# A change to a kernel

A Trainium2 kernel in raw Bass. Each change is traced through the code before it is run; then its result is given, and at the end why.

## The inputs

From the reference program:

~~~python
D_MODEL = 1024
BATCH = 1
SEQ = 512
DEPTH = 1
RWKV_HEADS = 8
RWKV_HEAD_DIM = 64
RWKV_WIDTH = RWKV_HEADS * RWKV_HEAD_DIM
DECAY_LORA = 32
ICLR_LORA = 32
VRES_LORA = 32
GATE_LORA = 96
SGU_GROUPS = 4
SGU_WIDTH = 256
SGU_CHUNK = 128
CONV_WIDTH = 256
CONV_KERNEL = 31
N_BRANCHES = 3
OFF_R = 0
OFF_K = OFF_R + RWKV_WIDTH
OFF_V = OFF_K + RWKV_WIDTH
OFF_WL = OFF_V + RWKV_WIDTH
OFF_AL = OFF_WL + DECAY_LORA
OFF_GL = OFF_AL + ICLR_LORA
RWKV_COLS = OFF_GL + GATE_LORA
OFF_SGU = RWKV_COLS
OFF_CONV = OFF_SGU + 2 * SGU_WIDTH
OFF_GATE = OFF_CONV + 2 * CONV_WIDTH
IN_COLS = OFF_GATE + N_BRANCHES * D_MODEL
OFF_VRES = IN_COLS
N_EXPERTS = 32
N_GROUPS = 4
EXPERTS_PER_GROUP = N_EXPERTS // N_GROUPS
TOP_K = 2
D_EXPERT = 512
EXPERT_BLOCK = 256
ALPHA = (2 * DEPTH) ** 0.25
BETA = (8 * DEPTH) ** -0.25
LN_EPS = 1e-5
GN_EPS = 64e-5
kernel_name = 'hybrid_rwkv7_sgu_conformer_grouped_moe'
~~~

The reference program's inputs, by name, type and shape:

~~~text
x: float32 [1, 512, 1024]
w_in_first: float32 [1024, 5792]
w_in_rest: float32 [0, 1024, 5824]
rwkv_mu: float32 [1, 1696]
rwkv_mu_vres: float32 [0, 32]
rwkv_w0: float32 [1, 512]
rwkv_w_up: float32 [1, 32, 512]
rwkv_a0: float32 [1, 512]
rwkv_a_up: float32 [1, 32, 512]
rwkv_g_up: float32 [1, 96, 512]
rwkv_v0: float32 [0, 512]
rwkv_v_up: float32 [0, 32, 512]
rwkv_k_k: float32 [1, 512]
rwkv_k_a: float32 [1, 512]
rwkv_r_k: float32 [1, 8, 64]
rwkv_gn_g: float32 [1, 512]
rwkv_gn_b: float32 [1, 512]
rwkv_w_o: float32 [1, 512, 1024]
sgu_ln_g: float32 [1, 256]
sgu_ln_b: float32 [1, 256]
sgu_w: float32 [1, 4, 128, 128]
sgu_b: float32 [1, 4, 128]
sgu_w_o: float32 [1, 256, 1024]
conv_dw: float32 [1, 31, 256]
conv_db: float32 [1, 256]
conv_ln_g: float32 [1, 256]
conv_ln_b: float32 [1, 256]
conv_w_o: float32 [1, 256, 1024]
w_out: float32 [1, 1024, 1024]
ln1_g: float32 [1, 1024]
ln1_b: float32 [1, 1024]
router_w: float32 [1024, 32]
router_b: float32 [32]
moe_w_gate: float32 [1, 32, 1024, 512]
moe_w_up: float32 [1, 32, 1024, 512]
moe_w_down: float32 [1, 32, 512, 1024]
ln2_g: float32 [1, 1024]
ln2_b: float32 [1, 1024]
~~~

## The kernel

This version passes the check below. Parts that the changes do not touch are left out, as marked.

~~~python
from contextlib import ExitStack
import numpy as np
import concourse.bass as bass
from concourse import mybir
F32 = mybir.dt.float32
I32 = mybir.dt.int32
U32 = mybir.dt.uint32
ALU = mybir.AluOpType
ACT = mybir.ActivationFunctionType
AX_X = mybir.AxisListType.X
ADD, SUB, MUL, MAX = ALU.add, ALU.subtract, ALU.mult, ALU.max
P = 128
T, D = 512, 1024
KT = D // P
TT = T // P
HD = 64
RW = 512
HP = RW // P
LORA_W, LORA_A, LORA_G = 32, 32, 96
SGU = 256
# ... lines 21 to 26 left out
ALPHA = 2 ** 0.25
LN_EPS, GN_EPS = 1e-5, 64e-5
DECAY_SCALE = float(np.exp(-0.5))
N_EXP, GROUPS, TOPK, FE = 32, 4, 2, 512
PER_GROUP = N_EXP // GROUPS
SLOTS = 64
MORE = T * TOPK // SLOTS - 1
PASSES = N_EXP + MORE + 1
GU = KT * 2 * FE
WD = FE // P * D
# ... lines 37 to 42 stand in the diff
def constant_table():
    i, j = np.arange(P)[:, None], np.arange(P)[None, :]
    same64, same16 = i // 64 == j // 64, i // 16 == j // 16
    ic, jc = i % HD, np.arange(HD)[None, :]
    blocks = {
# ... lines 48 to 55 left out
        "ones": np.ones((P, P), bool),
        "earlier": i < j,
        "slot_iota": j % SLOTS + 0 * i,
# ... lines 59 to 65 stand in the diff
    at, parts = 0, []
    for name, b in blocks.items():
        CONSTS[name] = (at, b.shape[1])
# ... lines 69 to 71 left out
TABLE = constant_table()
FILL = {"prep": 13, "turned": 2, "scores": 5, "solve": 1, "chain": 1, "y": 1, "mean": 2, "var": 0}
EARLY_FILL = {"v_norm": 8, "conv_sum": 8, "conv_sq": 4, "conv_norm": 12}
CHUNKS = T // HD
GATE_TILES, EARLY = 3 * D // P, 4
# ... lines 77 to 112 left out
def program(nc, x_tok, xT, w_in, par, table, lora, rows, sgu_b, sgu_wT, w_o, w_out, router_w, zeros, w_gu, w_down, out):
    with ExitStack() as ctx:
        def sb(name, shape, dt=F32):
            return ctx.enter_context(nc.sbuf_tensor(name, shape, dt))
        def sem(name):
# ... lines 118 to 134 stand in the diff
            at, n = CONSTS[name]
            return const[:, at:at + n]
        def par_col(c):
            return par_sb[:, c:c + 1]
        CLG_S, GNG_S, EPS_CONV, EPS_GN = N_PAR, N_PAR + 2, N_PAR + 6, N_PAR + 7
        class Cut:
            def __init__(self, base):
                self.at = base
            def __call__(self, n, **split):
                v = arena[:, self.at:self.at + n]
                self.at += n
                assert self.at <= ARENA, self.at
                return v.rearrange(split["r"], **split["k"]) if split else v
        cut = Cut(0)
# ... lines 149 to 164 left out
        cut = Cut(0)
# ... lines 166 to 183 left out
        state = arena[:, 4 * T:6 * T].rearrange("p (c h n) -> p c h n", c=CHUNKS, h=2)
        y_, yc, ysq, yrs, yn = bT, kT, bH, kH, cum
        cut = Cut(0)
# ... lines 187 to 243 stand in the diff
        s_proj = sem("proj_done")
        s_projfree = sem("proj_read")
        s_rawfree = sem("raw_read")
# ... lines 247 to 251 left out
        s_convacc, s_convsum, s_convsq, s_convvar, s_convn = map(sem, ["conv_acc", "conv_sum", "conv_sq", "conv_var", "conv_norm"])
        s_convout = sem("conv_out_ready")
        s_vln, s_mix, s_sguout = map(sem, ["v_normed", "mixed_in_psum", "sgu_out_ready"])
        s_early = sem("early_done")
        s_vstat, s_vroot, s_convroot = map(sem, ["v_variance", "v_deviation", "conv_deviation"])
        s_norm, s_yroot, s_lnvar, s_lnroot = map(sem, ["kk_norm", "y_deviation", "ln_variance", "ln_deviation"])
        s_lora_in = sem("lora_in")
        s_lora, s_th = sem("lora_shifted"), sem("lora_activated")
        s_z, s_iclr, s_decay = map(sem, ["z_in_psum", "iclr_ready", "decay_ready"])
        s_sq, s_ss, s_pr, s_bs, s_ch = map(sem, ["kk_squared", "kk_norm_psum", "rk_product", "bonus_psum", "channels_ready"])
        s_v = sem("v_ready")
        s_tr, s_tma, s_tmd = map(sem, ["turned", "turned_out_act", "turned_out_dve"])
# ... lines 264 to 268 left out
        s_ymm, s_y, s_mu, s_yc, s_var, s_out = map(sem, ["y_psum", "y_out", "y_mean", "y_centred", "y_var", "pair_done"])
        s_wo = [sem(f"w_o_in{n}") for n in range(2)]
        s_wout, s_xtok = map(sem, ["w_out_in", "x_tok_in"])
# ... lines 272 to 290 stand in the diff
        @block.sync
        def _(sp):
            wv = w_in.rearrange("(k p) c -> p k c", p=P)
            for k in range(0, KT, 2):
                sp.dma_start(xT_sb[:, k:k + 2, :], xT[:, k:k + 2, :]).then_inc(s_x[k // 2], 16)
                for n in range(2):
                    sp.dma_start(ring[:, n, k:k + 2, :], wv[:, k:k + 2, TILES[n][0]:TILES[n][0] + P]).then_inc(s_x[k // 2], 16)
            for n, (c0, w) in enumerate(TILES):
                if n < 2:
                    continue
                if n >= RING:
                    sp.wait_ge(s_proj, phase_after(n - RING))
                sp.dma_start(ring[:, n % RING, :, 0:w], wv[:, :, c0:c0 + w]).then_inc(s_win[n % RING], 16)
# ... lines 304 to 311 stand in the diff
            sp.wait_ge(s_out, HP)
            sp.dma_start(rw_sb[:, :, :], router_w.rearrange("(k p) e -> p k e", p=P)).then_inc(s_rw, 16)
            sp.dma_start(rb_sb[:, :], rows[:, 2 * SGU + 4 * D:].partition_broadcast(P).rearrange("p a e -> p (a e)")).then_inc(s_rw, 16)
# ... lines 315 to 347 stand in the diff
                    sp.wait_ge(s_used, used + c + 2)
                    n = c * CHUNK
                    src = w_gu[bass.ds(e, 1), :, n:n + CHUNK] if n < GU else w_down[bass.ds(e, 1), :, n - GU:n - GU + CHUNK]
                    sp.dma_start(w_chunk[b][c], src.rearrange("a p n -> (a p) n")).then_inc(s_w[b][c], 16)
# ... lines 352 to 367 stand in the diff
            pool.wait_ge(s_x[KT // 2 - 1], 48)
            pool.dma_start(sgu_w, sgu_wT).then_inc(s_small, 16)
            pool.dma_start(sgu_ln, rows[:, 0:2 * SGU].partition_broadcast(P).rearrange("p a (i d) -> p (a i) d", i=2)).then_inc(s_small, 16)
            for g in range(4):
                pool.dma_start(sgu_bias[HD * (g % 2):HD * (g % 2) + HD, g // 2, :],
                               sgu_b[g:g + 1, :].partition_broadcast(HD).rearrange("p a q -> p (a q)")).then_inc(s_sgub, 16)
            pool.memset(conv_in[:, :, 0:TAPS - 1], 0.0).then_inc(s_pads, 1)
            pool.memset(raw[:, :, 0:1], 0.0).then_inc(s_pads, 1)
# ... lines 376 to 383 left out
            for hp in range(HP):
# ... lines 385 to 389 left out
                for h in range(2):
                    pool.memset(state[KS[h], 0, h, :], 0.0).then_inc(s_init, 1)
                    pool.wait_ge(s_init, 4 * hp + 2 * h + 1)
                    pool.tensor_copy(state[VS[h], :, h, :],
                                     C("ident_twice")[VS[h], :].unsqueeze(1).broadcast_to([HD, CHUNKS, HD])).then_inc(s_init, 1)
                    pool.wait_ge(s_init, 4 * hp + 2 * h + 2)
                for h in range(2):
                    end = cum[KS[h], :].rearrange("p (c n) -> p c n", c=CHUNKS)[:, :, HD - 1:HD].broadcast_to([HD, CHUNKS, HD])
                    pool.tensor_tensor(diag[h][KS[h], :].rearrange("p (c n) -> p c n", c=CHUNKS),
                                       C("ident_twice")[KS[h], :].unsqueeze(1).broadcast_to([HD, CHUNKS, HD]), end, MUL).then_inc(s_diag, 1)
                    pool.wait_ge(s_diag, 2 * hp + h + 1)
            pool.wait_ge(s_init, 4 * HP)
            for m in range(KT):
                pool.wait_ge(s_m3, m + 1)
# ... lines 404 to 449 stand in the diff
            state_ = {"phase": 0, "raw": 0, "seq": 0}
            def take(out, func, rows_=P, **kw):
                ph = state_["phase"]
# ... lines 453 to 456 left out
            def take_raw(rows_=P):
# ... lines 458 to 464 left out
                act.activation(raw[0:rows_, n % 2, 1:T + 1], proj[0:rows_, ph % 2, :], ACT.Copy).then_inc(s_projfree, 1)
# ... lines 466 to 488 left out
            act.activation(wl_al[0:LORA_W, :], wl_al[0:LORA_W, :], ACT.Tanh).then_inc(s_th, 1)
            act.activation(gl[0:LORA_G, :], gl[0:LORA_G, :], ACT.Sigmoid).then_inc(s_th, 1)
# ... lines 491 to 494 left out
            act.activation(conv_rs, bank[:, 1, :], ACT.Sqrt, bias=par_col(EPS_CONV)).then_inc(s_convroot, 1)
            for i in range(2):
                act.wait_ge(s_convn, i + 1)
                act.wait_ge(s_scaled, 1)
                act.activation(conv_out[:, i, :], conv_sq[:, i, :], ACT.Silu, bias=par_col(CLB + i),
                               scale=par_col(CLG_S + i)).then_inc(s_convout, 1)
            evac_gates(EARLY_FILL["conv_norm"])
            act.wait_ge(s_early, 1)
            for hp in range(HP):
# ... lines 504 to 506 left out
                act.activation(decay, bank[:, 0, :], ACT.Sigmoid, bias=par_col(W0 + hp)).then_inc(s_decay, 1)
                act.activation(iclr, bank[:, 1, :], ACT.Sigmoid, bias=par_col(A0 + hp)).then_inc(s_iclr, 1)
                act.wait_ge(s_cumlog, hp + 1)
                act.activation(cum, inv, ACT.Exp, scale=-DECAY_SCALE)
                act.activation(inv, inv, ACT.Exp, scale=DECAY_SCALE).then_inc(s_cum, 1)
# ... lines 512 to 548 left out
                act.activation(yrs, bank[:, 1, :], ACT.Sqrt, bias=par_col(EPS_GN)).then_inc(s_yroot, 1)
                evac_gates(FILL["var"])
            for c in range(TT + 1):
                if c < TT:
                    act.wait_ge(s_lnvar, c + 1)
                    act.activation(ln_rs[:, c:c + 1], ln_rs[:, c:c + 1], ACT.Sqrt).then_inc(s_lnroot, 1)
                if c:
# ... lines 556 to 590 stand in the diff
            def then(ins):
                seq["n"] += 1
                ins.then_inc(s_dve, 1)
                dve.wait_ge(s_dve, seq["n"])
# ... lines 595 to 615 left out
            def shift(dst, mu, rows_=P, done=None):
# ... lines 617 to 620 left out
                now, before = raw[0:rows_, n % 2, 1:T + 1], raw[0:rows_, n % 2, 0:T]
                then(dve.tensor_tensor(dst, before, now, SUB))
                dve.scalar_tensor_tensor(dst, dst, par_sb[0:rows_, MU + mu:MU + mu + 1], now, MUL, ADD).then_inc(s_rawfree, 1)
# ... lines 624 to 638 left out
            dve.tensor_tensor(sgu_v, sgu_v, sgu_ln[:, 1:2, :].broadcast_to([P, TT, SGU]), ADD).then_inc(s_vln, 1)
# ... lines 640 to 642 left out
            dve.sem_inc(s_lora, 2)
# ... lines 644 to 668 left out
            for hp in range(HP):
# ... lines 670 to 704 left out
                def mask(name, n=P):
                    at = CONSTS[name][0]
# ... lines 707 to 718 left out
                dve.tensor_tensor(both(ZT), both(L16T), mask("ident"), ADD).then_inc(s_scev, 1)
# ... lines 720 to 765 left out
            for m in range(KT):
                dve.wait_ge(s_mm3, m + 1)
                if m == 0:
                    dve.wait_ge(s_projfree, phase_of_gate(GATE_TILES - 1) + 1)
                if m:
                    dve.wait_ge(s_merged, m)
                for n in range(3):
                    ins = dve.tensor_tensor(mtmp[:, n, :], bank[:, 3 * (m % 2) + n, :], gates[:, KT * n + m, :], MUL)
                ins.then_inc(s_m3, 1)
            dve.wait_ge(s_xtok, 16)
            for c in range(TT):
                for i in range(2):
# ... lines 778 to 780 left out
                    dve.scalar_tensor_tensor(part, part, ALPHA, proj[:, n % 2, :], MUL, ADD).then_inc(s_pre, 1)
# ... lines 782 to 786 left out
                dve.tensor_scalar(ln_rs[:, c:c + 1], ln_mv[:, c, 1:2], LN_EPS, None, ADD).then_inc(s_lnvar, 1)
# ... lines 788 to 790 left out
                if c == 0:
                    dve.wait_ge(s_lnrows, 16)
                then(dve.tensor_tensor(x1[:, c, :], x1[:, c, :], ln_rows[:, 0, :], MUL))
                dve.tensor_tensor(x1[:, c, :], x1[:, c, :], ln_rows[:, 1, :], ADD).then_inc(s_x1, 1)
# ... lines 795 to 811 left out
            then(dve.tensor_tensor(g4[1], g4[1], bc("group_left", TT), MUL))
            then(dve.tensor_reduce(small[:, 0, 0:TT], g4[1], AX_X, MAX))
            then(dve.tensor_tensor(g4[2], g4[1], small[:, 0, 0:TT].unsqueeze(2).broadcast_to([P, TT, GROUPS]), ALU.is_equal))
# ... lines 815 to 823 stand in the diff
                then(dve.tensor_reduce(best, pick, AX_X, MAX))
                then(dve.tensor_tensor(pick, pick, best.unsqueeze(2).broadcast_to([P, TT, N_EXP]), ALU.is_equal))
                if k == 0:
# ... lines 827 to 835 stand in the diff
            work4 = work.rearrange("p (k c) e -> p k c e", k=TOPK)
            for k in range(TOPK):
                ins = dve.tensor_tensor(work4[:, k, :, :], hot[:, k, :, :], scores[:, :, :], MUL)
# ... lines 839 to 847 left out
            for k in range(TOPK):
                ins = dve.tensor_tensor(work4[:, k, :, :], hot[:, k, :, :], rank_ps, MUL)
            dve.memset(count[:, 3, :], 0.0)
# ... lines 851 to 858 stand in the diff
            then(dve.tensor_reduce(count[:, EXTRA, :], over, AX_X, ADD))
            then(dve.tensor_tensor_scan(count[:, INCL, :], count[:, EXTRA, :], count[:, ZERO, :], 0.0, ADD, ADD))
            dve.tensor_reduce(small[:, QUOT, :], quot, AX_X, ADD)
# ... lines 862 to 865 left out
            then(dve.tensor_tensor(small[:, PASS_, :], small[:, BASE, :], small[:, QUOT, :], ADD))
            dve.tensor_copy(extra_i[:, :], count[:, EXTRA, :])
            dve.tensor_copy(first_i[:, :], count[:, FIRST, :]).then_inc(s_first, 1)
# ... lines 869 to 887 stand in the diff
                dve.wait_ge(s_silu, p + 1)
                dve.tensor_tensor(h_e, h_silu, bank[:, 0, FE // 2:FE], MUL).then_inc(s_h, 1)
                turned(p + 1)
                dve.wait_ge(s_hTp, p + 1)
                dve.tensor_copy(hT, bank[:, 3, 0:FE // 2].rearrange("p (c s) -> p c s", c=2)).then_inc(s_hT, 1)
            def turned(p):
                dve.wait_ge(s_xeTp, p + 1)
                dve.tensor_copy(xeT, bank[:, 2, :].rearrange("p (c s) -> p c s", c=4)).then_inc(s_xeT, 1)
            turned(0)
            with dve.Fori(0, N_EXP) as i:
                one_pass(i)
            dve.wait_ge(s_more, 1)
            more = dve.value_load(more_i[0:1, 0:1], min_val=0, max_val=MORE)
# ... lines 901 to 925 stand in the diff
            def open_phase():
                ph = st["phase"]
                st["phase"] += 1
# ... lines 929 to 996 left out
            for hp in range(HP):
# ... lines 998 to 1012 left out
                pe.matmul(bank[:, 2, :], C("head_ones"), sq, start=True, stop=True).then_inc(s_ss, 1)
# ... lines 1014 to 1047 left out
                more = FILL["solve"]
# ... lines 1049 to 1069 left out
                for g in range(2):
                    pe.wait_ge(s_dd, 18 * hp + 14 + g + 1)
                    for j in range(TT):
                        at, t = slice(j * P, (j + 1) * P), [slice(HD * c, HD * c + HD) for c in range(2)]
# ... lines 1074 to 1104 left out
            for m in range(KT):
                if m % 4 == 0:
                    pe.wait_ge(s_wo[m // 4], 16)
                if m >= 2:
                    pe.wait_ge(s_m3, m - 1)
# ... lines 1110 to 1116 left out
                ins.then_inc(s_mm3, 1)
            def mix(c):
                for i in range(2):
# ... lines 1120 to 1122 left out
                    for k in range(KT):
                        if n == 0:
                            pe.wait_ge(s_merged, k + 1)
# ... lines 1126 to 1128 left out
            def turn_x1(c):
                pe.wait_ge(s_x1, c + 1)
# ... lines 1131 to 1134 left out
                ins.then_inc(s_x1Tp, 1)
            def router(c):
# ... lines 1137 to 1140 left out
                if c == TT - 1:
                    ins.then_inc(s_scp, 1)
# ... lines 1143 to 1145 left out
            pe.wait_ge(s_m3, KT)
# ... lines 1147 to 1157 left out
            pe.matmul(bank[:, 5, 0:TT * N_EXP], C("earlier"), chosen[:, 1:, :], start=False, stop=True).then_inc(s_rank, 1)
# ... lines 1159 to 1165 left out
            pe.wait_ge(s_tab, 1)
            def turn(p):
                pe.wait_ge(s_xe, p * 16 + 16)
# ... lines 1169 to 1171 left out
                ins.then_inc(s_xeTp, 1)
            def one_pass(p, b, loads, last):
                pe.wait_ge(s_xeT, p + 1)
                gu = [v.rearrange("p (k h n) -> p k h n", k=2, h=2) for v in w_chunk[b][0:4]]
                for k in range(KT):
                    if k % 2 == 0:
                        pe.wait_ge(s_w[b][k // 2], loads)
                    for h in range(2):
                        ins = pe.matmul(bank[SLOTS * h:SLOTS * h + SLOTS, 0, :], xeT[:, k % 4, SLOTS * (k // 4):SLOTS * (k // 4) + SLOTS],
                                        gu[k // 2][:, k % 2, h, :], start=(k == 0), stop=(k == KT - 1))
                    if k == KT - 1:
                        ins.then_inc(s_hp, 1)
                    elif k % 2 == 1 and last:
                        ins.then_inc(s_used, 1)
                turn(p + 1)
                pe.wait_ge(s_h, p + 1)
                for c in range(2):
                    ins = pe.transpose(bank[:, 3, c * P:(c + 1) * P], h_e[:, c * P:(c + 1) * P], C("ident"))
                ins.then_inc(s_hTp, 1)
# ... lines 1191 to 1197 stand in the diff
                        pe.wait_ge(s_w[b][4 + f // 2], loads)
                    for h in range(2):
                        ins = pe.matmul(bank[SLOTS * h:SLOTS * h + SLOTS, 1, :], hT[:, f % 2, SLOTS * (f // 2):SLOTS * (f // 2) + SLOTS],
                                        wd[f // 2][:, f % 2, h, :], start=(f == 0), stop=(f == 3))
                    if f == 1 and last:
                        ins.then_inc(s_used, 1)
                ins.then_inc(s_yp, 1)
            turn(0)
            pe.wait_ge(s_first, 1)
            pe.sem_inc(s_yp, 1)
            def expert(e, b, loads):
                extra = pe.value_load(extra_i[0:1, bass.ds(e, 1)], min_val=0, max_val=MORE)
                first = pe.value_load(first_i[0:1, bass.ds(e, 1)], min_val=0, max_val=PASSES - 2)
                pe.wait_ge(s_yp, first + 1)
                pe.sem_inc(s_used, 1)
                with pe.If(extra > 0):
                    with pe.Fori(0, extra) as n:
                        one_pass(first + n, b, loads, False)
                one_pass(first + extra, b, loads, True)
# ... lines 1217 to 1224 stand in the diff
    import concourse.bacc as bacc
    from concourse.bass_utils import run_bass_kernel_spmd
    a = {k: np.asarray(v) for k, v in inputs.items()}
    mu = a["rwkv_mu"][0]
    cols = [tiles_of(mu[0:3 * RW])]
    for at, n in ((OFF_WL, LORA_W + LORA_A), (OFF_GL, LORA_G)):
# ... lines 1231 to 1237 left out
    lora = np.zeros((P, 2, RW), np.float32)
# ... lines 1239 to 1261 left out
    for name, v in arrays.items():
        arrays[name] = v = np.ascontiguousarray(v)
        aps.append(nc.dram_tensor(name, v.shape, mybir.dt.from_np(v.dtype), kind="ExternalInput").ap())
# ... lines 1265 to 1268 left out
~~~

## The check

Each version is built for the chip and then run in the instruction-level simulator with its race detector on. The run must end, and the outputs must be finite and agree with the reference within bounds. A version can fail by a data race, a semaphore race, a deadlock, NaN or inf, wrong values, a read of memory that it has not written, or a refusal by the build. The simulator fills memory that was never written with NaN and refuses most reads of bytes that still belong to an earlier tile.

## Change 1, to the kernel above

~~~diff
--- before.py
+++ after.py
@@ -37,6 +37,7 @@
 CHUNK = 2 * 2 * FE
 NCH = (GU + WD) // CHUNK
 BIG = 1e30
+POOL_TILES = 2
 MU, W0, A0, KK_, KA_, RK_, GNG, GNB, CDB, CLG, CLB, CDW = 0, 14, 18, 22, 26, 30, 34, 38, 42, 44, 46, 48
 N_PAR = CDW + 2 * TAPS
 CONSTS = {}
@@ -59,7 +60,7 @@
         "iota": np.arange(64)[None, :] + np.zeros((P, 1)),
         "expert_left": N_EXP - np.arange(N_EXP)[None, :] + np.zeros((P, 1)),
         "group_left": GROUPS - np.arange(GROUPS)[None, :] + np.zeros((P, 1)),
-        "token": np.arange(P)[:, None] + P * (np.arange(TOPK * TT) % TT)[None, :],
+        "half_row": 2 * (np.arange(P)[:, None] + P * (np.arange(TOPK * TT) % TT)[None, :]) - 4 * T,
         "multiples": SLOTS * np.arange(1, T // SLOTS)[None, :] + np.zeros((P, 1)),
         "half": np.arange(P)[:, None] // SLOTS,
     }
@@ -118,17 +119,18 @@
             return ctx.enter_context(nc.semaphore(name))
         const = sb("const", [P, TABLE.shape[1]])
         par_sb = sb("par_sb", [P, N_PAR + 8])
-        lora_sb = sb("lora_sb", [P, 2, RW])
+        late_sb = sb("late_sb", [P, 2 * RW + 2 * T])
+        lora_sb = late_sb[:, 0:2 * RW].rearrange("p (i n) -> p i n", i=2)
         xT_sb = sb("xT_sb", [P, KT, T])
         ring = sb("ring", [P, RING, KT, P])
         gates = sb("gates", [P, GATE_TILES, T])
         branches = sb("branches", [P, HP + 4, T])
         rwkv_out, sgu_out, conv_out = branches[:, 0:HP, :], branches[:, HP:HP + 2, :], branches[:, HP + 2:, :]
         raw = sb("raw", [P, 2, T + 1])
-        wl_al = sb("wl_al", [P, T])
-        gl = sb("gl", [P, T])
-        ARENA = 23700
+        wl_al, gl = late_sb[:, 2 * RW:2 * RW + T], late_sb[:, 2 * RW + T:2 * RW + 2 * T]
+        ARENA = 23100
         arena = sb("arena", [P, ARENA])
+        pass_sb = sb("pass_sb", [P, T + FE // 2])
         proj = ctx.enter_context(nc.psum_tensor("proj", [P, 2, T], F32))
         bank = ctx.enter_context(nc.psum_tensor("bank", [P, 6, T], F32))
         def C(name):
@@ -187,57 +189,63 @@
         wout_sb = cut(KT * D, r="p (k n) -> p k n", k=dict(k=KT))
         merged = cut(KT * T, r="p (k t) -> p k t", k=dict(k=KT))
         wo_sb = cut(8 * D, r="p (k n) -> p k n", k=dict(k=8))
+        routing_at = cut.at
         mtmp = cut(3 * T, r="p (i t) -> p i t", k=dict(i=3))
+        xT_flat = xT_sb[:, :, :].rearrange("p k t -> p (k t)")
+        x1 = ring[:, :, :, :].rearrange("p s k c -> p s (k c)")
+        ln_rows = xT_flat[:, 0:2 * D].rearrange("p (i d) -> p i d", i=2)
+        x1T = xT_flat[:, 2 * D:2 * D + 2 * KT * P].rearrange("p (b k t) -> p b k t", b=2, k=KT)
+        SETS = 4
+        gates_flat = gates[:, :, :].rearrange("p g t -> p (g t)")
+        homes = [gates_flat, arena[:, 0:GU + WD], arena[:, GU + WD:GU + WD + 5 * CHUNK], late_sb[:, :],
+                 ring[:, :, :, :].rearrange("p s k c -> p s (k c)").rearrange("p s n -> p (s n)"), xT_flat,
+                 branches[:, :, :].rearrange("p k t -> p (k t)")]
+        pieces = [h[:, n * CHUNK:(n + 1) * CHUNK] for h, k in zip(homes, (6, 6, 5, 1, 2, 2, 2)) for n in range(k)]
+        w_chunk = [pieces[NCH * b:NCH * (b + 1)] for b in range(SETS)]
+        assert KT * D + KT * T == GU + WD == GATE_TILES * T and N_EXP % SETS == 0 and routing_at == GU + WD + 4 * CHUNK
+        cut = Cut(routing_at)
+        pass_hot = cut(8 * 3 * PASSES, r="p (n i q) -> p n i q", k=dict(n=8, i=3))
+        rt = [cut(n) for n in (TOPK * TT * N_EXP, N_EXP * (T // SLOTS - 1), TOPK * TT * (T // SLOTS - 1))]
+        assert cut.at <= routing_at + CHUNK
+        cut = Cut(GU + WD + 5 * CHUNK)
         ln_stat = cut(TT * 12, r="p (c s) -> p c s", k=dict(c=TT))
         ln_mv = cut(TT * 2, r="p (c s) -> p c s", k=dict(c=TT))
         ln_rs = cut(TT)
-        x1 = ring[:, :, :, :].rearrange("p s k c -> p s (k c)")
-        ln_rows = xT_sb[:, :, :].rearrange("p k t -> p (k t)").rearrange("p (i d) -> p i d", i=4)
-        small_end = cut.at
-        SETS = 3
-        flat = [gates[:, :, :].rearrange("p g t -> p (g t)"), arena[:, 0:GU + WD]]
-        w_chunk = [[v[:, c * CHUNK:(c + 1) * CHUNK] for c in range(NCH)] for v in flat]
-        flat = [ring[:, :, :, :].rearrange("p s k c -> p (s k c)"), xT_sb[:, :, :].rearrange("p k t -> p (k t)"),
-                branches[:, :, :].rearrange("p k t -> p (k t)")]
-        w_chunk.append([v[:, c * CHUNK:(c + 1) * CHUNK] for v in flat for c in range(2)])
-        assert KT * D + KT * T == GU + WD == GATE_TILES * T
-        cut = Cut(KT * D + KT * T)
-        x1T = cut(2 * KT * P, r="p (b k t) -> p b k t", k=dict(b=2, k=KT))
-        slot_hot = cut(8 * P, r="p (n s) -> p n s", k=dict(n=8))
-        pass_hot = cut(8 * 3 * PASSES, r="p (n i q) -> p n i q", k=dict(n=8, i=3))
-        xe = cut(T)
         xeT = cut(T, r="p (c s) -> p c s", k=dict(c=4))
-        h_silu, h_e = cut(FE // 2), cut(FE // 2)
-        hT = cut(FE // 2, r="p (c s) -> p c s", k=dict(c=2))
-        y_e = cut(T)
-        assert cut.at <= KT * D + KT * T + 8 * D
-        cut = Cut(small_end)
-        rt = [cut(2 * TT * N_EXP) for _ in range(4)]
-        assert cut.at <= ARENA
-        pair_y = arena[:, 0:8 * D].rearrange("p (n d) -> p n d", n=8)
-        lora_flat, raw_flat = lora_sb[:, :, :].rearrange("p i n -> p (i n)"), raw[:, :, :].rearrange("p i n -> p (i n)")
-        place = {"lora": 0, "raw": 0}
+        xe, h_silu = pass_sb[:, 0:T], pass_sb[:, T:T + FE // 2]
+        at = CONSTS["ident"][0] + P
+        y_e, h_e = const[:, at:at + T], const[:, at + T:at + T + FE // 2]
+        hT = const[:, at + T + FE // 2:at + T + FE].rearrange("p (c s) -> p c s", c=2)
+        assert at == P and at + T + FE <= TABLE.shape[1]
+        x1_back = gates_flat[:, 0:TT * D].rearrange("p (c d) -> p c d", c=TT)
+        y_lower = gates_flat[:, TT * D:2 * TT * D].rearrange("p (c d) -> p c d", c=TT)
+        ln2_rows = gates_flat[:, 2 * TT * D:2 * TT * D + 2 * D].rearrange("p (i d) -> p i d", i=2)
+        y_upper = arena[:, 0:TT * D].rearrange("p (c d) -> p c d", c=TT)
+        raw_flat = raw[:, :, :].rearrange("p i n -> p (i n)")
+        place = {"late": 0, "raw": 0}
         def late(where, flat, n):
             at = place[where]
             place[where] += n
             return flat[:, at:at + n]
-        rw_sb = late("lora", lora_flat, KT * N_EXP).rearrange("p (k e) -> p k e", k=KT)
-        rb_sb = late("lora", lora_flat, N_EXP)
-        scores = late("lora", lora_flat, TT * N_EXP).rearrange("p (c e) -> p c e", c=TT)
-        sel = late("lora", lora_flat, TT * N_EXP).rearrange("p (c e) -> p c e", c=TT)
-        top8 = late("lora", lora_flat, TT * GROUPS * 8).rearrange("p (n e) -> p n e", e=8)
-        grp = late("lora", lora_flat, 3 * TT * GROUPS).rearrange("p (i n) -> p i n", i=3)
-        hot = late("lora", lora_flat, TOPK * TT * N_EXP).rearrange("p (k c e) -> p k c e", k=TOPK, c=TT)
-        assert place["lora"] <= 2 * RW
+        rw_sb = late("late", late_sb, KT * N_EXP).rearrange("p (k e) -> p k e", k=KT)
+        rb_sb = late("late", late_sb, N_EXP)
+        scores = late("late", late_sb, TT * N_EXP).rearrange("p (c e) -> p c e", c=TT)
+        sel = late("late", late_sb, TT * N_EXP).rearrange("p (c e) -> p c e", c=TT)
+        top8 = late("late", late_sb, TT * GROUPS * 8).rearrange("p (n e) -> p n e", e=8)
+        grp = late("late", late_sb, 3 * TT * GROUPS).rearrange("p (i n) -> p i n", i=3)
+        hot = late("late", late_sb, TOPK * TT * N_EXP).rearrange("p (k c e) -> p k c e", k=TOPK, c=TT)
+        slot_hot = late("late", late_sb, 8 * P).rearrange("p (n s) -> p n s", n=8)
+        assert place["late"] <= 2 * RW + 2 * T
         chosen = late("raw", raw_flat, (TT + 1) * N_EXP).rearrange("p (c e) -> p c e", c=TT + 1)
         small = late("raw", raw_flat, 12 * TOPK * TT).rearrange("p (i n) -> p i n", i=12)
         count = late("raw", raw_flat, 6 * N_EXP).rearrange("p (i n) -> p i n", i=6)
-        gate_tab, idx_f, _ = (late("raw", raw_flat, n) for n in (PASSES, PASSES, 1))
-        idx_tab, idx_now, pos_i, more_i, extra_i, first_i = (late("raw", raw_flat, n).bitcast(I32) for n in (PASSES, 1, TOPK * TT, 1, N_EXP, N_EXP))
+        gate_tab = late("raw", raw_flat, PASSES)
+        idx_tab, row_tab, idx_now, row_now, more_i, extra_i, first_i = (
+            late("raw", raw_flat, n).bitcast(I32) for n in (PASSES, PASSES, 1, 1, 1, N_EXP, N_EXP))
         warm = late("raw", raw_flat, 2)
         assert place["raw"] <= 2 * (T + 1)
         x1_dram = nc.dram_tensor("x1_rows", (T * 2, D // 2), F32).ap()
-        y_dram = nc.dram_tensor("y_rows", (PASSES * SLOTS, D), F32).ap()
+        y_dram = nc.dram_tensor("y_rows", (T * TOPK * 2, D // 2), F32).ap()
         s_x = [sem(f"xT_in{n}") for n in range(KT // 2)]
         s_const, s_par, s_small, s_lnrows, s_sgub = map(sem, ["const_in", "par_in", "sgu_par_in", "ln_rows_in", "sgu_bias_in"])
         s_win = [sem(f"ring_in{i}") for i in range(RING)]
@@ -272,19 +280,17 @@
         s_mm3, s_mread, s_m3, s_merged = map(sem, ["branches_psum", "branches_read", "products_ready", "merged_ready"])
         s_mx, s_pre = sem("mixed_psum"), sem("residual_added")
         s_x1, s_st = sem("x1_ready"), sem("stored")
-        s_yfree = sem("ye_bank_free")
-        s_begun, s_ypad, s_more, s_x1s = map(sem, ["gathers_begun", "y_rows_zeroed", "further_passes_ready", "gather_order"])
+        s_begun, s_more = map(sem, ["gathers_begun", "further_passes_ready"])
         s_first, s_x1back, s_lnback = map(sem, ["first_passes_ready", "x1_back", "ln2_rows_in"])
-        assert (N_EXP - 3) % SETS == SETS - 1
         s_x1st, s_rw = sem("x1_stored"), sem("router_par_in")
         s_x1Tp, s_x1T, s_scp, s_score = map(sem, ["x1T_psum", "x1T_out", "scores_in_psum", "scores_ready"])
         s_chosen, s_rank, s_hot, s_tabp, s_tab, s_idxf = map(sem, ["chosen_ready", "rank_psum", "one_hots_ready", "table_psum", "tables_ready", "indices_float"])
-        s_w = [[sem(f"w_in{b}_{c}") for c in range(NCH)] for b in range(3)]
+        s_w = [[sem(f"w_in{b}_{c}") for c in range(NCH)] for b in range(SETS)]
         s_used = sem("w_used")
-        s_idx, s_xe, s_xe0 = sem("index_ready"), sem("tokens_in"), sem("tokens_zeroed")
+        s_idx, s_xe, s_xe0, s_row = sem("index_ready"), sem("tokens_in"), sem("tokens_zeroed"), sem("rows_ready")
         s_xeTp, s_xeT, s_hp, s_silu, s_h, s_hTp, s_hT, s_yp, s_ye, s_yst = map(
             sem, ["xeT_psum", "xeT_out", "h_psum", "silu_ready", "h_ready", "hT_psum", "hT_out", "ye_psum", "ye_ready", "ye_stored"])
-        s_pair, s_x2 = [sem(f"pair_in{n}") for n in range(TOPK * TT)], [sem(f"x2_ready{c}") for c in range(TT)]
+        s_lower, s_upper, s_x2 = sem("lower_rows_in"), [sem(f"upper_rows_in{c}") for c in range(TT)], [sem(f"x2_ready{c}") for c in range(TT)]
         s_norm2, s_gain2, s_scale2 = sem("ln2_normed"), sem("ln2_gained"), sem("ln2_scale")
         s_lnvar2, s_lnroot2 = sem("ln2_variance"), sem("ln2_deviation")
         block = ctx.enter_context(nc.Block())
@@ -304,8 +310,6 @@
                 if n == RING - 1:
                     sp.dma_start(const[:, :], table).then_inc(s_const, 16)
                     sp.dma_start(lora_sb[:, :, :], lora).then_inc(s_lora_in, 16)
-            for q in range(N_EXP, PASSES):
-                sp.dma_start(y_dram[q * SLOTS:(q + 1) * SLOTS, :], zeros).then_inc(s_ypad, 16)
             sp.wait_ge(s_dm, 20 * HP)
             for i in range(2):
                 sp.dma_start(wo_sb[:, :, T * i:T * i + T], w_o.rearrange("(k p) n -> p k n", p=P)[:, :, T * i:T * i + T]).then_inc(s_wo[i], 16)
@@ -315,33 +319,35 @@
             sp.dma_start(wout_sb, w_out.rearrange("(k p) n -> p k n", p=P)).then_inc(s_wout, 16)
             sp.wait_ge(s_proj, phase_after(len(TILES) - 1))
             sp.dma_start(x1, x_tok.rearrange("(c p) d -> p c d", p=P)).then_inc(s_xtok, 16)
-            sp.dma_start(ln_rows, rows[:, 2 * SGU:2 * SGU + 4 * D].partition_broadcast(P).rearrange("p a (i d) -> p (a i) d", i=4)).then_inc(s_lnrows, 16)
+            sp.dma_start(ln_rows, rows[:, 2 * SGU:2 * SGU + 2 * D].partition_broadcast(P).rearrange("p a (i d) -> p (a i) d", i=2)).then_inc(s_lnrows, 16)
             def chunk_src(e, c):
                 n = c * CHUNK
                 return w_gu[e, :, n:n + CHUNK] if n < GU else w_down[e, :, n - GU:n - GU + CHUNK]
             def load(b, c, e):
                 sp.dma_start(w_chunk[b][c], chunk_src(e, c)).then_inc(s_w[b][c], 16)
-            for m in (TT, KT):
-                sp.wait_ge(s_m3, m)
-                for c in range(m // TT - 1, NCH, 2):
-                    load(0, c, 0)
+            sp.wait_ge(s_m3, TT)
+            for c in (0, 2, 4):
+                load(0, c, 0)
             sp.wait_ge(s_mm3, KT)
+            for c in range(4):
+                load(2, c, 2)
             for c in (4, 5):
-                load(2, c, 2)
-            def store_x1(c):
-                sp.wait_ge(s_x1, c + 1)
-                sp.dma_start(x1_dram.rearrange("(t h) d -> t (h d)", h=2)[c * P:(c + 1) * P, :], x1[:, c, :]).then_inc(s_x1st, 16)
-            for c in range(TT - 1):
-                store_x1(c)
+                load(3, c, 3)
+            sp.wait_ge(s_m3, KT)
+            for c in (1, 3, 5):
+                load(0, c, 0)
             sp.wait_ge(s_mx, 2 * TT)
             for c in range(NCH):
                 load(1, c, 1)
-            store_x1(TT - 1)
-            for c in (2, 3):
-                load(2, c, 2)
+            sp.wait_ge(s_x1, TT)
+            load(3, 2, 3)
+            sp.wait_ge(s_scp, 1)
+            load(3, 3, 3)
             sp.wait_ge(s_x1st, 16 * TT)
-            sp.wait_ge(s_x1Tp, TT)
             for c in (0, 1):
+                load(3, c, 3)
+            sp.wait_ge(s_tab, 1)
+            for c in (4, 5):
                 load(2, c, 2)
             def reload(e, b, used):
                 for c in range(NCH):
@@ -352,16 +358,20 @@
             with sp.Fori(1, N_EXP // SETS) as i:
                 for b in range(SETS):
                     reload(sp.snap(i * SETS + b, min_val=0, max_val=N_EXP - 1), b, i * (SETS * NCH) + (b - SETS) * NCH)
-            for e in range(N_EXP // SETS * SETS, N_EXP):
-                for c in range(NCH):
-                    sp.wait_ge(s_used, (e - SETS) * NCH + c + 2)
-                    load(e % SETS, c, e)
-            sp.wait_ge(s_used, (N_EXP - 2) * NCH + 1)
-            sp.dma_start(x1, x1_dram.rearrange("(c p h) d -> p c (h d)", p=P, h=2)).then_inc(s_x1back, 16)
-            sp.dma_start(ln_rows[:, 2:4, :], rows[:, 2 * SGU + 2 * D:2 * SGU + 4 * D].partition_broadcast(P).rearrange("p a (i d) -> p (a i) d", i=2)).then_inc(s_lnback, 16)
+            sp.wait_ge(s_used, (N_EXP - 3) * NCH + 1)
+            sp.dma_start(x1_back, x1_dram.rearrange("(c p h) d -> p c (h d)", p=P, h=2)).then_inc(s_x1back, 16)
+            sp.dma_start(ln2_rows, rows[:, 2 * SGU + 2 * D:2 * SGU + 4 * D].partition_broadcast(P).rearrange("p a (i d) -> p (a i) d", i=2)).then_inc(s_lnback, 16)
+            y_rows = y_dram.rearrange("(c p k h) d -> k p c (h d)", p=P, k=TOPK, h=2)
+            before = sp.value_load(first_i[0:1, N_EXP - 1:N_EXP], min_val=0, max_val=PASSES - 2)
+            sp.wait_ge(s_yst, before * 16)
+            sp.dma_start(y_lower, y_rows[0]).then_inc(s_lower, 16)
+            more = sp.value_load(more_i[0:1, 0:1], min_val=0, max_val=MORE)
+            sp.wait_ge(s_yst, more * 16 + 16 * N_EXP)
+            for c in range(TT):
+                sp.dma_start(y_upper[:, c, :], y_rows[1, :, c, :]).then_inc(s_upper[c], 16)
             for c in range(TT):
                 sp.wait_ge(s_x2[c], 1)
-                sp.dma_start(out[c * P:(c + 1) * P, :], x1[:, c, :]).then_inc(s_st, 16)
+                sp.dma_start(out[c * P:(c + 1) * P, :], x1_back[:, c, :]).then_inc(s_st, 16)
             sp.wait_ge(s_st, 16 * TT)
         @block.gpsimd
         def _(pool):
@@ -404,46 +414,49 @@
                 pool.tensor_tensor(mtmp[:, 0, :], mtmp[:, 0, :], mtmp[:, 1, :], ADD).then_inc(s_pool, 1)
                 pool.wait_ge(s_pool, m + 1)
                 pool.tensor_tensor(merged[:, m, :], mtmp[:, 0, :], mtmp[:, 2, :], ADD).then_inc(s_merged, 1)
-            pool.wait_ge(s_mm3, KT)
-            pool.wait_ge(s_merged, KT)
             pool.memset(xe, 0.0).then_inc(s_xe0, 1)
             pool.wait_ge(s_xe0, 1)
             pool.wait_ge(s_x1st, 16 * TT)
             pool.wait_ge(s_tab, 1)
-            last_half_row, last_row = pool.to_reg(2 * T - 1), pool.to_reg(PASSES * SLOTS - 1)
+            last_half_row, last_row = pool.to_reg(2 * T - 1), pool.to_reg(2 * TOPK * T - 1)
             def gather(p):
                 pool.tensor_copy(idx_now[:, 0:1], idx_tab[:, bass.ds(p, 1)]).then_inc(s_idx, 1)
                 pool.wait_ge(s_idx, p + 1)
                 pool.sem_inc(s_begun, 1)
                 pool.indirect_dma_start(xe, None, x1_dram, bass.IndirectOffsetOnAxis(ap=idx_now[:, 0:1], axis=0),
                                         bounds_check=last_half_row, oob_is_err=False).then_inc(s_xe, 16)
-            def one_pass(p):
+            def next_tokens(p):
                 pool.wait_ge(s_xe, p * 16 + 16)
                 pool.wait_ge(s_xeTp, p + 1)
                 gather(p + 1)
+            def scatter(p):
+                pool.tensor_copy(row_now[:, 0:1], row_tab[:, bass.ds(p, 1)]).then_inc(s_row, 1)
+                pool.wait_ge(s_row, p + 1)
+                pool.wait_ge(s_ye, p + 2)
+                pool.indirect_dma_start(y_dram, bass.IndirectOffsetOnAxis(ap=row_now[:, 0:1], axis=0), y_e, None,
+                                        bounds_check=last_row, oob_is_err=False).then_inc(s_yst, 16)
+            def one_pass(p):
+                next_tokens(p + 1)
+                scatter(p)
             gather(0)
-            with pool.Fori(0, N_EXP) as i:
+            pool.wait_ge(s_xe, 16)
+            pool.wait_ge(s_xeTp, 1)
+            gather(1)
+            with pool.Fori(0, N_EXP - 1) as i:
                 one_pass(i)
             pool.wait_ge(s_more, 1)
             more = pool.value_load(more_i[0:1, 0:1], min_val=0, max_val=MORE)
             with pool.If(more > 0):
                 with pool.Fori(0, more) as i:
-                    one_pass(i + N_EXP)
+                    one_pass(i + (N_EXP - 1))
+            scatter(more + (N_EXP - 1))
             pool.wait_ge(s_xe, more * 16 + 16 * (N_EXP + 1))
-            pool.wait_ge(s_yst, more * 32 + 32 * (N_EXP + 1))
-            pool.sem_inc(s_begun, 1)
-            for c in range(TT):
-                for k in range(TOPK):
-                    n = TOPK * c + k
-                    pool.indirect_dma_start(pair_y[:, n, :], None, y_dram,
-                                            bass.IndirectOffsetOnAxis(ap=pos_i[:, k * TT + c:k * TT + c + 1], axis=0),
-                                            bounds_check=last_row, oob_is_err=False).then_inc(s_pair[n], 16)
             pool.wait_ge(s_lnback, 16)
-            for c in range(TT - 1):
+            for c in range(POOL_TILES):
                 pool.wait_ge(s_norm2, c + 1)
-                pool.tensor_tensor(x1[:, c, :], x1[:, c, :], ln_rows[:, 2, :], MUL).then_inc(s_gain2, 1)
+                pool.tensor_tensor(x1_back[:, c, :], x1_back[:, c, :], ln2_rows[:, 0, :], MUL).then_inc(s_gain2, 1)
                 pool.wait_ge(s_gain2, c + 1)
-                pool.tensor_tensor(x1[:, c, :], x1[:, c, :], ln_rows[:, 3, :], ADD).then_inc(s_x2[c], 1)
+                pool.tensor_tensor(x1_back[:, c, :], x1_back[:, c, :], ln2_rows[:, 1, :], ADD).then_inc(s_x2[c], 1)
         @block.scalar
         def _(act):
             act.dma_start(par_sb[:, 0:N_PAR], par).then_inc(s_par, 16)
@@ -556,35 +569,37 @@
                     act.wait_ge(s_x1Tp, c)
                     b = 2 * ((c - 1) % 2)
                     act.activation(x1T[:, (c - 1) % 2, :, :], bank[:, b:b + 2, :].rearrange("p b (k t) -> p (b k) t", k=4), ACT.Copy).then_inc(s_x1T, 1)
+                    act.dma_start(x1_dram.rearrange("(t h) d -> t (h d)", h=2)[(c - 1) * P:c * P, :], x1[:, c - 1, :]).then_inc(s_x1st, 16)
             act.wait_ge(s_scp, 1)
             act.activation(scores[:, :, :], bank[:, 4, 0:TT * N_EXP].rearrange("p (c e) -> p c e", c=TT), ACT.Sigmoid).then_inc(s_score, 1)
             act.wait_ge(s_tab, 1)
-            act.sem_inc(s_yfree, 1)
-            act.sem_inc(s_yst, 32)
+            act.sem_inc(s_ye, 1)
             def one_pass(p):
                 act.activation(warm[:, 1:2], warm[:, 0:1], ACT.Silu)
                 act.wait_ge(s_hp, p + 1)
                 act.activation(h_silu, bank[:, 0, 0:FE // 2], ACT.Silu).then_inc(s_silu, 1)
                 act.wait_ge(s_yp, p + 2)
-                act.wait_ge(s_yst, p * 32 + 32)
+            def store_ready(p):
                 act.activation(y_e, bank[:, 1, :], ACT.Copy, scale=gate_tab[:, bass.ds(p, 1)]).then_inc(s_ye, 1)
-                act.wait_ge(s_ye, p + 1)
-                act.sem_inc(s_yfree, 1)
-                dst = y_dram.rearrange("(q s) (h d) -> q h s d", s=SLOTS, h=2)
-                for h in range(2):
-                    act.dma_start(dst[bass.ds(p, 1), h, :, :].rearrange("q s d -> (q s) d"), y_e[SLOTS * h:SLOTS * h + SLOTS, :]).then_inc(s_yst, 16)
-            with act.Fori(0, N_EXP) as i:
-                one_pass(i)
+            def later_pass(p):
+                one_pass(p + 1)
+                act.wait_ge(s_yst, p * 16 + 16)
+                store_ready(p + 1)
+            one_pass(0)
+            store_ready(0)
+            with act.Fori(0, N_EXP - 1) as i:
+                later_pass(i)
             act.wait_ge(s_more, 1)
             more = act.value_load(more_i[0:1, 0:1], min_val=0, max_val=MORE)
             with act.If(more > 0):
                 with act.Fori(0, more) as i:
-                    one_pass(i + N_EXP)
+                    later_pass(i + (N_EXP - 1))
             for c in range(TT):
                 act.wait_ge(s_lnvar2, c + 1)
                 act.activation(ln_rs[:, c:c + 1], ln_rs[:, c:c + 1], ACT.Sqrt).then_inc(s_lnroot2, 1)
-                act.wait_ge(s_scale2, c + 1)
-                act.activation(x1[:, c, :], x1[:, c, :], ACT.Identity, scale=ln_rs[:, c:c + 1], bias=ln_mv[:, c, 1:2]).then_inc(s_norm2, 1)
+                if c < TT - 1:
+                    act.wait_ge(s_scale2, c + 1)
+                    act.activation(x1_back[:, c, :], x1_back[:, c, :], ACT.Identity, scale=ln_rs[:, c:c + 1], bias=ln_mv[:, c, 1:2]).then_inc(s_norm2, 1)
         @block.vector
         def _(dve):
             seq = {"n": 0, "raw": 0}
@@ -815,9 +830,10 @@
             then(dve.tensor_tensor(sel_g, sel_g, grp[:, 2, :].unsqueeze(2).broadcast_to([P, NG, PER_GROUP]), MUL))
             then(dve.tensor_scalar(grp[:, 1, :], grp[:, 2, :], 1.0, BIG, SUB, MUL))
             then(dve.tensor_tensor(sel_g, sel_g, grp[:, 1, :].unsqueeze(2).broadcast_to([P, NG, PER_GROUP]), ADD))
-            best = small[:, 1, 0:TT]
+            GATE_, RANK, QUOT, BASE, PASS_, LEFT, TMP, ROW = range(2, 10)
             for k in range(TOPK):
                 pick = hot[:, k, :, :]
+                best = small[:, LEFT, k * TT:(k + 1) * TT]
                 then(dve.tensor_reduce(best, sel[:, :, :], AX_X, MAX))
                 then(dve.tensor_tensor(pick, sel[:, :, :], best.unsqueeze(2).broadcast_to([P, TT, N_EXP]), ALU.is_equal))
                 then(dve.tensor_tensor(pick, pick, bc("expert_left", TT), MUL))
@@ -827,9 +843,15 @@
                     then(dve.scalar_tensor_tensor(sel[:, :, :], pick, -3 * BIG, sel[:, :, :], MUL, ADD))
             dve.tensor_tensor(chosen[:, 1:, :], hot[:, 0, :, :], hot[:, 1, :, :], ADD).then_inc(s_chosen, 1)
             KC = TOPK * TT
+            row_base = small[:, 0, 4:5]
+            dve.tensor_scalar(row_base, C("half"), 8.0 * T, None, ADD)
             hot_f = hot[:, :, :, :].rearrange("p k c e -> p (k c) e")
             work = rt[0].rearrange("p (n e) -> p n e", n=KC)
-            GATE_, RANK, QUOT, EXP_, BASE, PASS_, POS, TMP, FLAG = range(2, 11)
+            left = [small[:, LEFT, k * TT:(k + 1) * TT] for k in range(TOPK)]
+            for k in range(TOPK):
+                ins = dve.tensor_tensor(small[:, ROW, k * TT:(k + 1) * TT], left[k], left[1 - k], ALU.is_lt)
+            then(ins)
+            dve.tensor_tensor(small[:, ROW, :], small[:, ROW, :], C("half_row"), ADD)
             def picked(dst, row):
                 then(dve.tensor_tensor(work, hot_f, row, MUL))
                 then(dve.tensor_reduce(small[:, dst, :], work, AX_X, ADD))
@@ -851,8 +873,8 @@
             then(ins)
             EXTRA, INCL, FIRST, ZERO = range(4)
             NM = T // SLOTS - 1
-            over = rt[2][:, 0:N_EXP * NM].rearrange("p (e n) -> p e n", n=NM)
-            quot = rt[3][:, 0:KC * NM].rearrange("p (e n) -> p e n", n=NM)
+            over = rt[1].rearrange("p (e n) -> p e n", n=NM)
+            quot = rt[2].rearrange("p (e n) -> p e n", n=NM)
             dve.tensor_reduce(small[:, RANK, :], work, AX_X, ADD)
             then(dve.tensor_tensor(over, bank[:, 5, TT * N_EXP:(TT + 1) * N_EXP].unsqueeze(2).broadcast_to([P, N_EXP, NM]), bc("multiples", N_EXP), ALU.is_gt))
             dve.tensor_tensor(quot, small[:, RANK, :].unsqueeze(2).broadcast_to([P, KC, NM]), bc("multiples", KC), ALU.is_ge)
@@ -869,19 +891,17 @@
             def over_passes(v):
                 return v.unsqueeze(2).broadcast_to([P, KC, PASSES])
             then(dve.tensor_tensor(pass_hot[:, :, 0, :], bc("iota", KC, PASSES), over_passes(small[:, PASS_, :]), ALU.is_equal))
-            dve.tensor_tensor(pass_hot[:, :, 1, :], pass_hot[:, :, 0, :], over_passes(C("token")), MUL)
-            dve.tensor_tensor(pass_hot[:, :, 2, :], pass_hot[:, :, 0, :], over_passes(small[:, GATE_, :]), MUL)
+            dve.tensor_tensor(pass_hot[:, :, 1, :], pass_hot[:, :, 0, :], over_passes(small[:, ROW, :]), MUL)
+            then(dve.tensor_tensor(pass_hot[:, :, 2, :], pass_hot[:, :, 0, :], over_passes(small[:, GATE_, :]), MUL))
+            dve.tensor_tensor(pass_hot[:, :, 0, :], pass_hot[:, :, 0, :], over_passes(C("half_row")), MUL)
             for n in range(0, KC, 2):
                 dve.tensor_tensor(slot_hot[:, n:n + 2, :], C("slot_iota").unsqueeze(1).broadcast_to([P, 2, P]),
                                   small[:, RANK, n:n + 2].unsqueeze(2).broadcast_to([P, 2, P]), ALU.is_equal).then_inc(s_hot, 1)
             dve.wait_ge(s_tabp, 1)
             tab = bank[:, 4, 0:3 * PASSES].rearrange("p (i q) -> p i q", i=3)
-            then(dve.tensor_scalar(idx_f[:, :], tab[:, 0, :], 1.0, -4.0 * T, SUB, MUL))
-            then(dve.scalar_tensor_tensor(idx_f[:, :], tab[:, 1, :], 2.0, idx_f[:, :], MUL, ADD))
             dve.tensor_copy(gate_tab[:, :], tab[:, 2, :])
-            dve.tensor_scalar(idx_tab[:, :], idx_f[:, :], C("half"), None, ADD).then_inc(s_tab, 1)
-            then(dve.scalar_tensor_tensor(small[:, POS, :], small[:, PASS_, :], float(SLOTS), small[:, RANK, :], MUL, ADD))
-            dve.tensor_copy(pos_i[:, :], small[:, POS, :])
+            dve.tensor_scalar(row_tab[:, :], tab[:, 1, :], 2.0, row_base, MUL, ADD)
+            dve.tensor_scalar(idx_tab[:, :], tab[:, 0, :], C("half"), 4.0 * T, ADD, ADD).then_inc(s_tab, 1)
             dve.tensor_copy(more_i[:, :], count[:, INCL, N_EXP - 1:N_EXP]).then_inc(s_more, 1)
             def one_pass(p, tokens_only=False):
                 dve.wait_ge(s_hp, p + 1)
@@ -901,25 +921,39 @@
             with dve.If(more > 0):
                 with dve.Fori(0, more) as i:
                     one_pass(i + N_EXP)
+            dve.wait_ge(s_x1back, 16)
+            dve.wait_ge(s_lower, 16)
             for c in range(TT):
-                if c == 0:
-                    dve.wait_ge(s_x1back, 16)
-                dve.wait_ge(s_pair[TOPK * c], 16)
-                then(dve.scalar_tensor_tensor(x1[:, c, :], x1[:, c, :], ALPHA, pair_y[:, 2 * c, :], MUL, ADD))
-                dve.wait_ge(s_pair[TOPK * c + 1], 16)
-                then(dve.tensor_tensor(x1[:, c, :], x1[:, c, :], pair_y[:, 2 * c + 1, :], ADD))
+                ins = dve.scalar_tensor_tensor(x1_back[:, c, :], x1_back[:, c, :], ALPHA, y_lower[:, c, :], MUL, ADD)
+            then(ins)
+            def variance(c):
+                dve.wait_ge(s_upper[c], 16)
+                then(dve.tensor_tensor(x1_back[:, c, :], x1_back[:, c, :], y_upper[:, c, :], ADD))
                 for i in range(2):
-                    ins = dve.bn_stats(ln_stat[:, c, 6 * i:6 * i + 6], x1[:, c, T * i:T * i + T])
+                    ins = dve.bn_stats(ln_stat[:, c, 6 * i:6 * i + 6], x1_back[:, c, T * i:T * i + T])
                 then(ins)
                 then(dve.bn_aggr(ln_mv[:, c, :], ln_stat[:, c, :]))
                 dve.tensor_scalar(ln_rs[:, c:c + 1], ln_mv[:, c, 1:2], LN_EPS, None, ADD).then_inc(s_lnvar2, 1)
+            def scales(c):
                 dve.wait_ge(s_lnroot2, c + 1)
                 then(dve.reciprocal(ln_rs[:, c:c + 1], ln_rs[:, c:c + 1]))
                 dve.scalar_tensor_tensor(ln_mv[:, c, 1:2], ln_mv[:, c, 0:1], -1.0, ln_rs[:, c:c + 1], MUL, MUL).then_inc(s_scale2, 1)
-            dve.wait_ge(s_norm2, TT)
+            def gain(c):
+                then(dve.tensor_tensor(x1_back[:, c, :], x1_back[:, c, :], ln2_rows[:, 0, :], MUL))
+                dve.tensor_tensor(x1_back[:, c, :], x1_back[:, c, :], ln2_rows[:, 1, :], ADD).then_inc(s_x2[c], 1)
+            variance(0)
+            for c in range(1, TT):
+                variance(c)
+                scales(c - 1)
             dve.wait_ge(s_lnback, 16)
-            then(dve.tensor_tensor(x1[:, TT - 1, :], x1[:, TT - 1, :], ln_rows[:, 2, :], MUL))
-            dve.tensor_tensor(x1[:, TT - 1, :], x1[:, TT - 1, :], ln_rows[:, 3, :], ADD).then_inc(s_x2[TT - 1], 1)
+            for c in range(POOL_TILES, TT - 1):
+                dve.wait_ge(s_norm2, c + 1)
+                gain(c)
+            c = TT - 1
+            dve.wait_ge(s_lnroot2, TT)
+            then(dve.reciprocal(ln_rs[:, c:c + 1], ln_rs[:, c:c + 1]))
+            then(dve.tensor_scalar(x1_back[:, c, :], x1_back[:, c, :], ln_mv[:, c, 0:1], ln_rs[:, c:c + 1], SUB, MUL))
+            gain(c)
         @block.tensor
         def _(pe):
             st = {"phase": 0, "tile": 0}
@@ -1191,7 +1225,7 @@
                 if last:
                     pe.sem_inc(s_used, 1)
                 pe.wait_ge(s_hT, p + 1)
-                pe.wait_ge(s_yfree, p + 1)
+                pe.wait_ge(s_ye, p + 1)
                 wd = [v.rearrange("p (f h n) -> p f h n", f=2, h=2) for v in w_chunk[b][4:6]]
                 for f in range(4):
                     if f % 2 == 0:
@@ -1217,8 +1251,6 @@
             with pe.Fori(0, N_EXP // SETS) as i:
                 for b in range(SETS):
                     expert(pe.snap(i * SETS + b, min_val=0, max_val=N_EXP - 1), b, i * 16 + 16)
-            for e in range(N_EXP // SETS * SETS, N_EXP):
-                expert(e, e % SETS, 16 * (e // SETS + 1))
 def tiles_of(v):
     return v.reshape(-1, P).T
 def kernel(**inputs):
~~~

### Trace

**1. Hunks in order.**
- Constants: `POOL_TILES`; "token" becomes "half_row" (same 8 columns).
- SBUF: `late_sb` (2048 words) merges lora, `wl_al` and `gl`; `ARENA` goes 23700→23100; `pass_sb` (768 words) is new.
- Layout: `SETS` 3→4. Weight pieces lie over gates, arena, `late_sb`, ring, xT and branches. `y_e`, `h_e`, `hT` go into `const`; `x1_back`, `y_lower`, `ln2_rows` into gates; `y_upper` into arena. `y_dram` is now 2048 half rows.
- Semaphores: `s_yfree`, `s_ypad`, `s_x1s`, `s_pair` go; `s_row`, `s_lower`, `s_upper` arrive.
- SP: load order, reload loop, final loads.
- Pool: gathers run two ahead, with an indirect scatter of y.
- ACT: stores x1, and waits on `s_yst` at 16 per pass.
- DVE: lower/upper flag, row table, pipelined last norm.
- PE: waits on `s_ye`; the tail experts go.

**2. Do the spaces add up?** GU=8192, WD=4096, CHUNK=2048. Pieces 6+6+5+1+2+2+2=24=4·6. `routing_at` = 8192+4096+8192 = 20480 = 12288+4·2048, as asserted. `pass_hot` 8·3·48=1152, `rt` 256+224+56: 1688 ≤ 2048. Tail: 22528+48+8+4+512 = 23100, exactly `ARENA`. `late` places 256+32+128+128+128+48+256+1024 = 2000 ≤ 2048. SBUF grows by 768−600 = 168 words, 672 bytes. Visible tensors, with four ring slots, sum to 51636 words (206544 bytes) without `const`; about 208 KiB usable is 53248 words, leaving 1612. `const` must hold at least 1152 and its full width is partly left out, as are the earlier arena cuts. Nothing printed exceeds a limit.

**3. Is each weight piece loaded into free bytes?** Set 0 chunks 0, 2, 4 are gate tiles 0–3, 8–11, 16–19, free after `s_m3` = 4; the others wait for 8. Set 2 chunks 0–3 are exactly `wo_sb`, after `s_mm3` = 8. Set 2 chunks 4 and 5 cover `pass_hot`/`rt` and `late_sb`, after `s_tab`, which follows `s_tabp`. Set 3 chunk 2 is `ln_rows`, after `s_x1` = 4; chunk 3 is `x1T`, after `s_scp`; chunks 0 and 1 are x1, after `s_x1st` = 64. Branches wait for `s_mm3`. Set 1 covers `wout_sb` and `merged`, after `s_mx` = 8. Each wait names the last reader.

**4. Do constants survive long enough?** Columns 128–1151 of `const` are overwritten by `y_e`, `h_e`, `hT`. ACT writes after `act.wait_ge(s_tab, 1)`; the DVE writes wait for `s_hp`, which PE raises after its own wait for `s_tab`. The last visible uses ("slot_iota", "half") precede it, and "earlier" is read before `s_rank`. Only "ident" is read in passes, and `assert at == P` protects it.

**5. Row arithmetic.** `best` ends as 32−e in `LEFT`; `left[k] < left[1-k]` is 1 for the higher expert. ROW = flag+2t−2048. `row_tab` = 2·ROW+4096+half = 4t+2·flag+half, matching `"(c p k h) d"`. An empty slot gives 4096+half, above 2047, and is skipped. `idx_tab` = 2t−2048+half+2048; empty gives at least 2048, above 1023. Column 0 of `pass_hot` is rescaled only after a `then` on its other readers. Every token has two distinct experts, so all 2048 rows are written and the zero padding is not missed. `xe` is still zeroed before the first gather.

**6. Pass pipeline.** ACT's initial increment makes `s_ye` = 1; store p makes p+2. PE pass 0 needs 1, pass 1 needs 2, which is store 0. Scatter 0 needs 2. ACT store 1 waits for `s_yst` = 16, so scatters complete singly. Pool first trip: gather 0, gather 1 after `s_xeTp` = 1, then `next_tokens(1)` waits for `s_xe` = 32 and `s_xeTp` = 2 (PE's `turn(1)` in pass 0), issues gather 2, and then scatter 0. Middle trip i=15: gather 17, scatter 15. Last, with more=15: i=45 gives gather 47, within 48 columns; the closing `scatter(more + 31)` is 46. PE's last `turn` needs exactly gather 47. No cycle appears.

**7. Can `row_now` be overwritten under scatter p−1?** `scatter(p)` starts with `pool.tensor_copy(row_now...)`, before any wait on scatter p−1's completion. Between them lie only the `s_xe` and `s_xeTp` waits of `next_tokens(p + 1)` and gather p+2; neither implies `s_yst` = 16p. The payload `y_e` is protected by ACT's wait; the index column is not protected by a completion wait. The Trainium skill's DMA page says Q7 cores compute SWDGE descriptors in software, so the indices are consumed at descriptor generation in the Pool instruction, ahead of the data movement. Its GPSIMD page warns that Pool instructions are no barrier between cores, so this is a remaining risk. Whether the detector holds the index read until DMA completion is not stated. Open, not a demonstrated failure.

**8. Does the early read of lower rows meet expert 31's scatters?** SP waits for `before * 16` with `before = first[31]`: all passes of experts 0–30 are stored, since scatters are serial. Expert 31 is always the higher index, so its rows have k=1, disjoint from `y_rows[0]`. By address there is no overlap. Upper rows wait for `more * 16 + 512`. `more_i` is written before `turned(0)` on DVE, which leads through `s_xeT`, PE and `s_used` to SP, so the missing `s_more` wait is covered.

**9. Reuse of gates.** PE adds 6 to `s_used` per expert. `s_used` ≥ 29·6+1 = 175 is the start of expert 29, after its `s_yp` wait, so expert 28 (the last in set 0) is finished. 4096+4096+2048 = 10240 ≤ 12288. `y_upper` covers set 1, expert 29, long finished.

**10. Final norm.** DVE: variance 0, variance 1, scales 0. ACT: root 0, then `s_scale2` = 1. ACT's root 1 follows, scales 1 waits for it; no cycle. `s_norm2` reaches 3: Pool uses 1 and 2, DVE uses 3. Tile 3 is normalised on DVE after `s_lnroot2` = 4. Scalars are fp32 [P,1] and legal.

**11. Weighing.** No certain fault appears. The riskiest new access is the `row_now` rewrite, closed only by descriptor generation in the preceding Pool instruction; next is the concurrent `y_lower` read, closed by `pool.wait_ge(s_ye, p + 2)` serialisation and disjoint rows. A pass is forecast, with a data race as the alternative.

Verdict before the run: it passes the check (chance of passing: 66 in 100).

### Result

The version failed with a data race.

~~~text
RaceCondition: Single-core race (core 0)
WRITE(raw) without proper synchronization with prior op READ(raw) that updates ye_stored to 16, but this WRITE only waited on ye_stored >= 0.
Prior Instruction I-610 :  PL DMACopy wait:S[ye_ready]>=R[Pool_tmp_586] out=[dt.float32@y_rows_set:[[512, 2048], [1, 512]]] in=[dt.float32@const_set+128:[[1332, 128], [1, 512]], dt.int32@raw_set+593:[[1026, 128], [1, 1]], R[Pool_val_2047_562]] queue=qPoolDynamic mode=Copy oob_is_err=False cce_op=AluOpType.bypass single_packet=False ant_dge_precooked=False  update:S[ye_stored]+=16
Current Instruction I-601 :  PL TensorCopy out=[dt.int32@raw_set+593:[[1026, 128], [1, 1]]] in=[dt.int32@raw_set:R[Pool_tmp_606][[1026, 128], [1, 1]]]  update:S[rows_ready]++1
~~~

## Trying a fix

Step 7 found it. I-610 is the scatter still reading `row_now` at raw column 593; I-601 is the next `scatter`'s `pool.tensor_copy(row_now...)`, which waited only on `ye_stored` >= 0 where 16 is needed. The copy must first wait for every earlier scatter's increment.

~~~diff
--- before.py
+++ after.py
@@ -431,4 +431,5 @@
                 gather(p + 1)
             def scatter(p):
+                pool.wait_ge(s_yst, p * 16)
                 pool.tensor_copy(row_now[:, 0:1], row_tab[:, bass.ds(p, 1)]).then_inc(s_row, 1)
                 pool.wait_ge(s_row, p + 1)
~~~

Before scatter p rewrites `row_now`, p scatters have each added 16 to `s_yst`, so the count 16p is exactly reachable and pass 0 waits for nothing. Those scatters were issued earlier and wait on nothing later, so no deadlock arises. No space changes. The main remaining risk is the `y_lower` read beside expert 31's scatters: the message prints a scatter's output as all 2048 rows, which the detector might treat as overlapping. Chance of passing: 69 in 100.

The patched version passed the check.

The run confirms that waiting for `s_yst` at 16p before the copy clears the race, and that the feared overlap of the `y_lower` read raised no fault; the patched version was not run on a chip. The patch cures the fault for the loop and the closing scatter alike. It gives up only the early index copy, since `pool.wait_ge(s_ye, p + 2)` already implied that count. Moving the copy below that wait would also order it.

## Why change 1 failed

The message supplies the deciding rule: an indirect DMA's read of its index operand lasts until the DMA's completion update, here the full `s_yst` increment. A rewrite of the column has to be ordered after that update. `scatter` does have a wait that implies it, `pool.wait_ge(s_ye, p + 2)`, but it stands after the copy.

Before the change there was nothing to protect. ACT stored y with plain DMAs at addresses computed from `p`, so no index column was read.

The chip is unclear (not run). In the loop, the gather's `s_idx` wait takes every core past the earlier scatter instruction. The closing scatter has no such wait, and the Trainium skill's GPSIMD page says that consecutive Pool instructions do not synchronise the cores. When the indices are last read, and whether this DMA synchronises the cores itself, stays open here.

The trace in hindsight. Step 7 found the exact pair and rightly saw that neither intervening wait implies `s_yst` = 16p. It went wrong by assuming that the indices are finished with once the Pool instruction has generated descriptors. It called the point open, but step 11 then counted it as closed by descriptor generation.

The printed gather gave the contrary pattern: `next_tokens` runs `pool.wait_ge(s_xe, p * 16 + 16)`, the full completion of the previous gather, before `idx_now` is rewritten. `scatter` had no counterpart ahead of its copy. The Trainium skill's DMA page also names the completion semaphore as the ordering an author has.

Step 7 also overlooked the `s_idx` wait inside the intervening gather, and did not test the closing `scatter(more + (N_EXP - 1))`, where no gather intervenes.

To carry over. When an indirect DMA is added to a loop with one reused index column, check that the column's rewrite is ordered after the previous DMA's full completion count, for example by a wait of its own or through another engine's; a wait that protects the payload later in the body does not cover it.
